# A change to a kernel

A Trainium2 kernel in raw Bass. Each change is traced through the code before it is run; then its result is given, and at the end why.

## The inputs

From the reference program:

~~~python
D_MODEL = 1024
BATCH = 1
SEQ = 1024
DEPTH = 1
DEC_BATCH = 8
DEC_SEQ = 4
PAST_LEN = 1024
PAGE_SIZE = 128
HEAD_DIM = 64
N_HEADS_A = D_MODEL // HEAD_DIM
D_ATTN = N_HEADS_A * HEAD_DIM
DILATED_BRANCHES = ((128, 1), (512, 4), (2048, 16))
MAX_WINDOW = max(w for w, _ in DILATED_BRANCHES)
BLK = 128
ATTN_SCALE = HEAD_DIM ** -0.5
N_BUCKETS = 32
MAX_EXACT = N_BUCKETS // 2
MAX_DISTANCE = MAX_WINDOW
SSM_HEAD_DIM = 64
N_HEADS_S = D_MODEL // SSM_HEAD_DIM
D_SSM = N_HEADS_S * SSM_HEAD_DIM
SSM_GROUPS = 2
D_STATE = 128
CONV_WIDTH = 4
CONV_DIM = D_SSM + 2 * SSM_GROUPS * D_STATE
SSD_CHUNK = 128
D_MIX = D_ATTN + D_SSM
D_IN_PROJ = 3 * D_ATTN + D_SSM + CONV_DIM + N_HEADS_S
D_FF = 4 * D_MODEL
EPS = 1e-6
kernel_name = 'hymba_dilated_ssd_decoder_step'
_drawn_inputs = setup_inputs
def setup_inputs(seed: int = 0) -> dict:
    key = jax.random.key(seed)
    ks = jax.random.split(key, 24)
    nrm = jax.random.normal
    win_buf = min(MAX_WINDOW, PAST_LEN)
    def gain(k, n):
        return 1.0 + 0.05 * nrm(k, (DEPTH, n), jnp.float32)
    dt0 = jnp.exp(jax.random.uniform(ks[12], (DEPTH, N_HEADS_S), jnp.float32, math.log(1e-3), math.log(1e-1)))
    return {
        'x_prompt': nrm(ks[0], (BATCH, SEQ, D_MODEL), jnp.float32),
        'x_sample': nrm(ks[1], (DEC_BATCH, DEC_SEQ, D_MODEL), jnp.float32),
        'cache_attn_k': nrm(ks[2], (DEPTH, DEC_BATCH, win_buf, N_HEADS_A, HEAD_DIM), jnp.float32),
        'cache_attn_v': nrm(ks[3], (DEPTH, DEC_BATCH, win_buf, N_HEADS_A, HEAD_DIM), jnp.float32),
        'state_conv': nrm(ks[4], (DEPTH, DEC_BATCH, CONV_WIDTH - 1, CONV_DIM), jnp.float32),
        'state_ssm': 0.1 * nrm(ks[5], (DEPTH, DEC_BATCH, N_HEADS_S, SSM_HEAD_DIM, D_STATE), jnp.float32),
        'norm_mix': gain(ks[6], D_MODEL),
        'w_in': nrm(ks[7], (DEPTH, D_MODEL, D_IN_PROJ), jnp.float32) * D_MODEL ** -0.5,
        'q_norm': gain(ks[8], HEAD_DIM),
        'k_norm': gain(ks[9], HEAD_DIM),
        'rel_bias': 0.5 * nrm(ks[10], (N_BUCKETS, N_HEADS_A), jnp.float32),
        'conv_w': nrm(ks[11], (DEPTH, CONV_WIDTH, CONV_DIM), jnp.float32) * CONV_WIDTH ** -0.5,
        'conv_b': 0.01 * nrm(ks[13], (DEPTH, CONV_DIM), jnp.float32),
        'dt_bias': dt0 + jnp.log(-jnp.expm1(-dt0)),
        'a_log': jnp.log(jax.random.uniform(ks[14], (DEPTH, N_HEADS_S), jnp.float32, 1.0, 16.0)),
        'd_skip': 1.0 + 0.1 * nrm(ks[15], (DEPTH, N_HEADS_S), jnp.float32),
        'ssm_norm': gain(ks[16], D_SSM),
        'w_out': nrm(ks[17], (DEPTH, D_MIX, D_MODEL), jnp.float32) * D_MIX ** -0.5,
        'norm_ffn': gain(ks[18], D_MODEL),
        'w_up': nrm(ks[19], (DEPTH, D_MODEL, D_FF), jnp.float32) * D_MODEL ** -0.5,
        'w_down': nrm(ks[20], (DEPTH, D_FF, D_MODEL), jnp.float32) * D_FF ** -0.5,
    }
def setup_inputs(seed=0):
    import zlib
    import numpy as np
    out = dict(_drawn_inputs(seed))
    spreads = {}
    factors = {'q_norm': 8.0, 'conv_b': 2.808}
    for name, (base, spread) in spreads.items():
        noise = np.random.default_rng([zlib.crc32(name.encode()), seed]).standard_normal(out[name].shape)
        drawn = base * np.exp(spread * noise) if base else spread * noise
        out[name] = jnp.asarray(drawn.astype(out[name].dtype))
    for name, factor in factors.items():
        out[name] = (out[name] * factor).astype(out[name].dtype)
    return out
~~~

## The kernel

This version passes the check below. Parts that the changes do not touch are left out, as marked.

~~~python
import math
from contextlib import ExitStack, contextmanager
import numpy as np
import concourse.bass as bass
from concourse import mybir
from concourse.alu_op_type import AluOpType as ALU
ACT = mybir.ActivationFunctionType
F32 = mybir.dt.float32
F32R = mybir.dt.float32r
AX = mybir.AxisListType.X
P = 128
D = 1024
KD = D // P
SEQ = 1024
NT = SEQ // P
NB_DEC, T_DEC = 8, 4
NS = NB_DEC * T_DEC
NTOK = SEQ + NS
NPAD = SEQ + P
PAST = 1024
HD = 64
NH = D // HD
NPAIR = NH // 2
XBC = 1536
NSTATE = 128
WIDTH = 4
# ... lines 27 to 29 left out
START = 1
NEG = -1e30
BRANCHES = ((128, 1), (512, 4), (2048, 16))
NBUCKET = 32
LMAX = PAST + T_DEC - 1
LLEN = LMAX + P
FAR = P
DENSE = 512
NKEY = FAR + DENSE + T_DEC
VT = (FAR + DENSE) // P
# ... lines 40 to 45 left out
C_IDENT, C_UPPER, C_LOWER, C_ONES, C_HEADONE = 0, P, 2 * P, 3 * P, 4 * P
C_UPPER_S, C_LOWER_S = 5 * P, 5 * P + NS
C_BMASK = C_LOWER_S + NS
C_BROW = C_BMASK + NB_DEC * NS
C_DIAG = C_BROW + NB_DEC
C_SEL = C_DIAG + D
C_END = C_SEL + T_DEC
def shape_constants():
    c = np.zeros((P, C_END), np.float32)
    r = np.arange(P)
    c[:, C_IDENT:C_IDENT + P] = np.eye(P)
    c[:, C_UPPER:C_UPPER + P] = r[:, None] <= r[None, :]
    c[:, C_LOWER:C_LOWER + P] = r[:, None] > r[None, :]
    c[:, C_ONES:C_ONES + P] = 1.0
    c[:, C_HEADONE:C_HEADONE + P] = r[:, None] // HD == r[None, :] // HD
    s = np.arange(NS)
    same = s[:, None] // T_DEC == s[None, :] // T_DEC
    c[:NS, C_UPPER_S:C_UPPER_S + NS] = same & (s[:, None] <= s[None, :])
    c[:NS, C_LOWER_S:C_LOWER_S + NS] = same & (s[:, None] > s[None, :])
# ... lines 65 to 73 stand in the diff
    exact = NBUCKET // 2
    df = np.maximum(dist, 1).astype(np.float32)
    top = max(w for w, _ in BRANCHES)
    large = exact + (np.log(df / np.float32(exact)) / np.float32(math.log(top / exact))
                     * np.float32(NBUCKET - exact)).astype(np.int32)
    bucket = np.where(dist < exact, np.maximum(dist, 0), np.minimum(large, NBUCKET - 1))
    out = np.zeros((NBUCKET + 1, LLEN), np.float32)
    out[bucket, np.arange(LLEN)] = 1.0
    count = sum(((dist >= 0) & (dist <= w) & (dist % d == 0)).astype(np.int32) for w, d in BRANCHES)
    out[NBUCKET] = np.where(count > 0, np.log(np.maximum(count, 1)), NEG)
    return out
class Kit:
    def __init__(self, nc, stack, dram):
        self.nc, self.stack = nc, stack
        self.dram = dram
        self.const = stack.enter_context(nc.sbuf_tensor("const", [P, C_END], F32))
        self.part_stack, self.unprimed = None, []
        self.const_loaded = self.sems("const_loaded")
        self.skewed = self.sems("bias_skewed")
    def sems(self, name, n=1):
        made = [(self.part_stack or self.stack).enter_context(self.nc.semaphore(f"{name}{i}")) for i in range(n)]
        if self.part_stack:
            self.part_sems += made
            self.unprimed += made
        return made if n > 1 else made[0]
    @contextmanager
    def part(self):
# ... lines 101 to 117 left out
    def settle(self, eng):
        eng.sem_inc(self.settled[eng.engine], 1)
    def c(self, start, width, rows=P):
        return self.const[0:rows, start:start + width]
# ... lines 122 to 137 left out
def distance_table(kit):
    nc, dram = kit.nc, kit.dram
    with ExitStack() as mem:
        onehot = mem.enter_context(nc.sbuf_tensor("onehot", [NBUCKET + 1, LLEN], F32))
        bias = mem.enter_context(nc.sbuf_tensor("bias_aug", [NBUCKET + 1, NH], F32))
        table = mem.enter_context(nc.sbuf_tensor("table", [NH, LLEN], F32))
        acc = mem.enter_context(nc.psum_tensor("table_ps", [P, 3 * 512], F32))
        loaded, made, copied, stored = (kit.sems(f"dist_{n}") for n in ("loaded", "made", "copied", "stored"))
        ones_set = kit.sems("dist_ones")
        with nc.Block() as block:
# ... lines 148 to 151 left out
            def _(sp):
                sp.dma_start(onehot[:], dram["onehot"]).then_inc(loaded, 16)
                sp.dma_start(bias[0:NBUCKET, :], dram["rel_bias"]).then_inc(loaded, 16)
                sp.wait_ge(copied, START + 1)
                sp.dma_start(dram["table"], table[:]).then_inc(stored, 16)
                sp.wait_ge(stored, START + 16)
                table_of, rows = dram["table"].tensor, dram["bias_rows"].rearrange("(h p) c -> h p c", h=NH)
                sp.dma_start(rows, bass.AP(table_of, LMAX - (NT - 1) * P, [[LLEN, NH], [-1, P], [1, SEQ]])
                             ).then_inc(kit.skewed, 16)
                rows = dram["bias_sample"].rearrange("(h t) c -> h t c", h=NH)
# ... lines 162 to 183 left out
def rms_split(kit, name, x, loads, gain, x_hi, x_lo):
    nc = kit.nc
    with ExitStack() as mem:
        sq = mem.enter_context(nc.sbuf_tensor(f"{name}_sq", [P, 2, NTOK], F32))
        rinv = mem.enter_context(nc.sbuf_tensor(f"{name}_rinv", [P, NTOK], F32))
        u = mem.enter_context(nc.sbuf_tensor(f"{name}_u", [P, 2, NTOK], F32))
        eps = mem.enter_context(nc.sbuf_tensor(f"{name}_eps", [P, 1], F32))
        acc = mem.enter_context(nc.psum_tensor(f"{name}_ps", [P, 3 * 512], F32))
        loaded = kit.sems(f"{name}_loaded", KD)
        squared, summed = kit.sems(f"{name}_squared", 2), kit.sems(f"{name}_summed", 2)
        rooted, inverted = kit.sems(f"{name}_rooted"), kit.sems(f"{name}_inverted")
# ... lines 195 to 242 left out
def project(kit, x_hi, x_lo, gains):
    nc, dram = kit.nc, kit.dram
    NQ, NX, NZ = QK_TILES, XBC_TILES, Z_TILES
    with ExitStack() as mem:
        def sb(n, s, d=F32):
            return mem.enter_context(nc.sbuf_tensor(n, s, d))
# ... lines 249 to 259 left out
        acc = [mem.enter_context(nc.psum_tensor(f"proj_ps{j}", [P, 3 * 512], F32)) for j in range(2)]
        ssq = [mem.enter_context(nc.psum_tensor(f"proj_ss{j}", [P, 512], F32)) for j in range(2)]
        w_loaded, w_hi_made, w_split = (kit.sems(f"w_{n}", 2) for n in ("loaded", "hi", "split"))
# ... lines 263 to 265 left out
        inverted, normed = kit.sems("qk_inverted", 2), kit.sems("qk_normed", 2)
        gained = kit.sems("qk_gained", 2)
        stored = kit.sems("proj_stored", 2)
        small = kit.sems("proj_small")
        zeroed = kit.sems("proj_zeroed")
# ... lines 271 to 275 left out
        with nc.Block() as block:
# ... lines 277 to 299 left out
            def _(pe):
                def main(n, j):
                    pe.wait_ge(w_split[j], START + n + 1)
                    pe.wait_ge(freed[j], START + n)
                    for k in range(KD):
                        for wt, xt in ((w_hi, x_hi), (w_hi, x_lo), (w_lo, x_hi)):
                            for c, w in GROUPS:
                                first = k == 0 and wt is w_hi and xt is x_hi
                                last = k == KD - 1 and wt is w_lo
# ... lines 309 to 334 left out
            def _(act):
                act.wait_ge(zeroed, START + 4)
                with act.Fori(0, NQ // 2) as i:
                    for j in range(2):
# ... lines 339 to 344 left out
                        for g, (c, w) in enumerate(GROUPS):
# ... lines 346 to 348 left out
                            act.activation(rinv[:, j, c:c + w], ssq[s][:, 0:w], ACT.Sqrt, bias=eps[:],
                                           scale=1.0 / HD).then_inc(rooted[s], 1)
# ... lines 351 to 353 left out
                with act.Fori(0, pairs) as i:
                    for j in range(2):
# ... lines 356 to 369 left out
                        act.activation(out[:, j, :], raw[:, j, :], ACT.Silu,
                                       bias=tap[:, j, WIDTH:WIDTH + 1]).then_inc(activated[j], 1)
# ... lines 372 to 439 left out
def project_tokens(kit, x_hi, x_lo):
    nc, dram = kit.nc, kit.dram
    NTT = NT + 1
    NV = D + NH
    with ExitStack() as mem:
        def sb(n, s, d=F32):
            return mem.enter_context(nc.sbuf_tensor(n, s, d))
# ... lines 447 to 450 left out
        bias = sb("dt_bias", [P, NH])
        acc = [mem.enter_context(nc.psum_tensor(f"v_ps{j}", [P, 3 * 512], F32)) for j in range(2)]
        w_loaded, w_hi_made, w_split = (kit.sems(f"wv_{n}", 2) for n in ("loaded", "hi", "split"))
        made, v_copied, dt_copied, stored = (kit.sems(f"v_{n}", 2) for n in ("made", "copied", "dt", "stored"))
        small, soft, dt_stored = kit.sems("dt_small"), kit.sems("dt_soft"), kit.sems("dt_stored")
        with nc.Block() as block:
# ... lines 457 to 473 left out
            def _(pe):
                for t in range(NTT):
# ... lines 476 to 479 left out
                    for k in range(KD):
                        if t == 0:
                            pe.wait_ge(w_split[k % 2], START + k // 2 + 1)
                        tok = slice(t * P, (t + 1) * P)
# ... lines 484 to 529 left out
def attend_prompt(kit):
    nc, dram = kit.nc, kit.dram
# ... lines 532 to 541 left out
    with ExitStack() as mem:
        def sb(n, s, d=F32):
            return mem.enter_context(nc.sbuf_tensor(n, s, d))
        q_raw, k_raw, v_raw = sb("att_q", [P, 2, 2, SEQ]), sb("att_k", [P, 2, 2, SEQ]), sb("att_v", [P, 2, NT, P])
        q_two = sb("att_q2", [P, 2, 2, SEQ], F32R)
        k_hi, k_lo = sb("att_khi", [P, 2, 2, SEQ], F32R), sb("att_klo", [P, 2, 2, SEQ], F32R)
        v_hi, v_lo = sb("att_vhi", [P, 2, NT, P], F32R), sb("att_vlo", [P, 2, NT, P], F32R)
        bias = sb("att_bias", [P, 2, 2, SEQ])
        logits, probs = sb("att_s", [P, 2, SEQ]), sb("att_p", [P, 2, SEQ])
        p_hi, p_lo = sb("att_pThi", [P, 2, NT, P], F32R), sb("att_pTlo", [P, 2, NT, P], F32R)
        top, neg, den, rden = (sb(f"att_{n}", [P, 2, 1]) for n in ("max", "negmax", "den", "rden"))
        oT = sb("att_oT", [P, 2, SEQ])
        s_ps = [mem.enter_context(nc.psum_tensor(f"att_s_ps{j}", [P, 1024], F32)) for j in range(2)]
        t_ps = [mem.enter_context(nc.psum_tensor(f"att_t_ps{j}", [P, 512], F32)) for j in range(2)]
        pv_ps = [mem.enter_context(nc.psum_tensor(f"att_pv_ps{j}", [P, 512], F32)) for j in range(2)]
        loaded, stored, pair_done = (kit.sems(f"att_{n}", 2) for n in ("loaded", "stored", "pair"))
        cast, split, prepared = (kit.sems(f"att_{n}", 2) for n in ("cast", "split", "prepared"))
        scored, biased, negated, exped = (kit.sems(f"att_{n}", 2) for n in ("scored", "biased", "negated", "exped"))
        inverted, normed = kit.sems("att_inverted", 2), kit.sems("att_normed", 2)
        flipped, hi_kept, lo_kept = (kit.sems(f"att_{n}", 2) for n in ("flipped", "hi", "lo"))
        multiplied, o_kept = kit.sems("att_multiplied", 2), kit.sems("att_okept", 2)
# ... lines 563 to 569 left out
        with nc.Block() as block:
            @block.sync
            def _(sp):
                sp.wait_ge(kit.skewed, 16 * (1 + 2 * T_DEC))
                with sp.Fori(0, NPAIR // 2) as i:
                    for jp in range(2):
                        pair = 2 * i + jp
                        sp.wait_ge(pair_done[jp], START + i)
                        for h in range(2):
                            for half in range(2):
                                rows = slice(half * HD, (half + 1) * HD)
# ... lines 581 to 602 left out
            def _(pe):
                def score(i, n):
                    jp, m, qt, h = items[n]
                    j = m % 2
                    if qt == 0 and h == 0:
                        pe.wait_ge(prepared[jp], START + i + 1)
                    pe.wait_ge(biased[j], START + nth(i, m))
                    for c in range(0, (qt + 1) * P, 512):
                        w = min(512, (qt + 1) * P - c)
                        q = q_two[:, jp, h, qt * P:(qt + 1) * P]
                        pe.matmul(s_ps[j][:, c:c + w], q, k_hi[:, jp, h, c:c + w], start=True, stop=False)
                        mm = pe.matmul(s_ps[j][:, c:c + w], q, k_lo[:, jp, h, c:c + w], start=False, stop=True)
                    mm.then_inc(scored[j], 1)
                def turn(i, n):
                    j = items[n][1] % 2
                    pe.wait_ge(normed[j], START + nth(i, items[n][1]) + 1)
                    for pn, b0, nb in pieces[n]:
                        s = pn % 2
                        pe.wait_ge(lo_kept[s], START + nth_piece(i, pn))
                        for b in range(nb):
                            mm = pe.transpose(t_ps[s][:, b * P:(b + 1) * P],
                                              probs[:, j, (b0 + b) * P:(b0 + b + 1) * P], kit.c(C_IDENT, P))
                        mm.then_inc(flipped[s], 1)
                def values(i, n):
                    jp, m, qt, h = items[n]
                    j = m % 2
                    pe.wait_ge(o_kept[j], START + nth(i, m))
                    cols = slice(h * HD, (h + 1) * HD)
                    for pn, b0, nb in pieces[n]:
                        pe.wait_ge(lo_kept[pn % 2], START + nth_piece(i, pn) + 1)
                        for b in range(b0, b0 + nb):
                            out = pv_ps[j][0:HD, 0:P]
                            pe.matmul(out, v_hi[:, jp, b, cols], p_hi[:, j, b, :], start=(b == 0), stop=False)
                            pe.matmul(out, v_hi[:, jp, b, cols], p_lo[:, j, b, :], start=False, stop=False)
                            mm = pe.matmul(out, v_lo[:, jp, b, cols], p_hi[:, j, b, :], start=False, stop=(b == qt))
                    mm.then_inc(multiplied[j], 1)
# ... lines 639 to 647 left out
            def _(dve):
                def bias_max(i, n):
# ... lines 650 to 656 left out
                    dve.tensor_tensor_reduce(out=logits[:, j, 0:w], in0=s_ps[j][:, 0:w],
                                             in1=bias[:, jp, h, SEQ - w:SEQ], scale=1.0, scalar=-3e38,
                                             op0=ALU.add, op1=ALU.max,
                                             accum_out=top[:, j, :]).then_inc(biased[j], 1)
                    dve.wait_ge(biased[j], START + nth(i, m) + 1)
                    dve.tensor_scalar(neg[:, j, :], top[:, j, :], -1.0, None, ALU.mult).then_inc(negated[j], 1)
                def normalise(i, n):
                    _, m, qt, _ = items[n]
                    j, w = m % 2, (qt + 1) * P
                    dve.wait_ge(exped[j], START + nth(i, m) + 1)
                    dve.reciprocal(rden[:, j, :], den[:, j, :]).then_inc(inverted[j], 1)
                    dve.wait_ge(inverted[j], START + nth(i, m) + 1)
                    dve.tensor_scalar(probs[:, j, 0:w], probs[:, j, 0:w], rden[:, j, :], None,
                                      ALU.mult).then_inc(normed[j], 1)
                def keep_low(i, n):
                    m = items[n][1]
                    j = m % 2
                    for pn, b0, nb in pieces[n]:
                        s = pn % 2
                        dve.wait_ge(hi_kept[s], START + nth_piece(i, pn) + 1)
                        dve.tensor_tensor(p_lo[:, j, b0:b0 + nb, :].rearrange("p b q -> p (b q)"), t_ps[s][:, 0:nb * P],
                                          p_hi[:, j, b0:b0 + nb, :].rearrange("p b q -> p (b q)").bitcast(F32),
                                          ALU.subtract).then_inc(lo_kept[s], 1)
                with dve.Fori(0, NPAIR // 2) as i:
                    for bm, nm, lo in steps(2, 1, 0):
# ... lines 682 to 685 left out
                        if lo is not None:
                            keep_low(i, lo)
            @block.scalar
            def _(act):
                def cast_pair(i, jp):
                    act.wait_ge(loaded[jp], START + LOADS * 16 * (i + 1))
                    act.activation(k_hi[:, jp], k_raw[:, jp], ACT.Copy)
                    act.activation(v_hi[:, jp], v_raw[:, jp], ACT.Copy)
                    act.activation(q_two[:, jp], q_raw[:, jp], ACT.Copy).then_inc(cast[jp], 1)
                def exponent(i, n):
                    _, m, qt, _ = items[n]
                    j, w = m % 2, (qt + 1) * P
                    act.wait_ge(negated[j], START + nth(i, m) + 1)
                    if n >= 2:
                        for pn, _, _ in pieces[n - 2]:
                            act.wait_ge(flipped[pn % 2], START + nth_piece(i, pn) + 1)
                    else:
                        act.wait_ge(flipped[0], START + SLOT_PIECES * i)
                        act.wait_ge(flipped[1], START + SLOT_PIECES * i)
                    act.activation(probs[:, j, 0:w], logits[:, j, 0:w], ACT.Exp, bias=neg[:, j, :],
                                   accum_out=den[:, j, :]).then_inc(exped[j], 1)
                def keep_high(i, n):
                    m = items[n][1]
                    j = m % 2
                    for k, (pn, b0, nb) in enumerate(pieces[n]):
                        act.wait_ge(flipped[pn % 2], START + nth_piece(i, pn) + 1)
                        if k == 0:
                            act.wait_ge(multiplied[j], START + nth(i, m))
                        act.activation(p_hi[:, j, b0:b0 + nb, :].rearrange("p b q -> p (b q)"),
                                       t_ps[pn % 2][:, 0:nb * P], ACT.Copy).then_inc(hi_kept[pn % 2], 1)
                def keep_out(i, n):
                    jp, m, qt, h = items[n]
                    j = m % 2
                    act.wait_ge(multiplied[j], START + nth(i, m) + 1)
                    if qt == 0 and h == 0:
                        act.wait_ge(stored[jp], START + 16 * i)
                    act.activation(oT[h * HD:(h + 1) * HD, jp, qt * P:(qt + 1) * P], pv_ps[j][0:HD, 0:P],
                                   ACT.Copy).then_inc(o_kept[j], 1)
                    if qt == NT - 1 and h == 1:
                        act.wait_ge(o_kept[j], START + nth(i, m) + 1)
                        act.sem_inc(pair_done[jp], 1)
                        act.dma_start(dram["mix"][bass.ds((2 * i + jp) * P, P), 0:SEQ], oT[:, jp, :]).then_inc(stored[jp], 16)
                def body(i, last):
                    for n, (hi, ex, out) in enumerate(steps(0, 2, -1)):
                        if n == N // 4:
                            cast_pair(i, 1)
                        if n == 3 * N // 4 and not last:
                            cast_pair(i + 1, 0)
                        if hi is not None:
                            keep_high(i, hi)
                        if ex is not None:
                            exponent(i, ex)
                        if out is not None:
                            keep_out(i, out)
                cast_pair(0, 0)
                with act.Fori(0, NPAIR // 2 - 1) as i:
                    body(i, False)
                body(NPAIR // 2 - 1, True)
                for jp in range(2):
                    act.wait_ge(stored[jp], START + 16 * (NPAIR // 2))
# ... lines 746 to 775 stand in the diff
                qk = dram["qk"].rearrange("(f p) t -> p f t", p=P)
                sp.dma_start(q_all[:], qk[:, 0:NPAIR, SEQ:NTOK]).then_inc(common, 16)
                sp.dma_start(k_new[:], qk[:, NPAIR:2 * NPAIR, SEQ:NTOK]).then_inc(common, 16)
                sp.dma_start(bias[:], dram["bias_sample"]).then_inc(common, 16)
# ... lines 780 to 909 stand in the diff
    nc, dram = kit.nc, kit.dram
    HG = NH // 2
    with ExitStack() as mem:
        def sb(n, s, d=F32):
            return mem.enter_context(nc.sbuf_tensor(n, s, d))
        def ps(n, w):
            return mem.enter_context(nc.psum_tensor(n, [P, w], F32))
        xbc, zT, dt = sb("ssd_xbc", [P, 2, XBC_TILES, P]), sb("ssd_z", [P, 2, KD, P]), sb("ssd_dt", [P, 2, NH])
        dta, decays = sb("ssd_dta", [P, NH]), sb("ssd_decays", [P, 3, NH])
        x_tok, xdt, xw = sb("ssd_x", [P, D]), sb("ssd_xdt", [P, D]), sb("ssd_xw", [P, D])
        b_tok, cb = sb("ssd_btok", [P, 2 * P]), sb("ssd_cb", [P, 2, P])
        steps, mixm = sb("ssd_steps", [P, 2, 4, P]), sb("ssd_m", [P, 4, 4, P])
        y, yT, state = sb("ssd_y", [P, D]), sb("ssd_yT", [P, 2, KD, P]), sb("ssd_state", [P, D])
        skipped = sb("ssd_skip", [P, KD, P])
        turn_ps, misc_ps, seg_ps = ps("ssd_turn", D), ps("ssd_misc", 512), ps("ssd_seg", 512)
        in_ps, off_ps = ps("ssd_in", D), ps("ssd_off", D)
        loaded = kit.sems("ssd_loaded", 2)
        (zeroed, dta_made, x_turned, bcb_made, sums_made, sums_exp, x_kept, xdt_made, xw_made, btok_kept, cb_masked,
         steps_made, seg_made, seg_exp, mix_made, in_made, off_made, y_scaled, y_summed, y_turned, skip_made, y_skipped,
         state_made, state_decayed, state_summed) = (kit.sems(f"ssd_{n}") for n in (
             "zeroed", "dta_done", "xturned", "bcb", "sums", "sumsexp", "xkept", "xdtdone", "xwdone", "btokkept",
# ... lines 931 to 933 left out
        stored, state_stored = kit.sems("ssd_stored", 2), kit.sems("ssd_ststored")
        def heads(ap):
            return ap.rearrange("p (h c) -> p h c", h=NH)
        def per_head(ap, w=HD):
            return ap.unsqueeze(2).broadcast_to([P, ap.shape[1], w])
        with nc.Block() as block:
            @block.sync
            def _(sp):
                def load(i, j):
                    sp.wait_ge(gated[j], START + i)
                    cols = bass.ds((2 * i + j) * P, P)
                    sp.dma_start(xbc[:, j], dram["xbc"][:, cols].rearrange("(f p) t -> p f t", p=P)).then_inc(loaded[j], 16)
                    sp.dma_start(zT[:, j], dram["z"][:, cols].rearrange("(f p) t -> p f t", p=P)).then_inc(loaded[j], 16)
                    sp.dma_start(dt[:, j, :], dram["dt"][cols, :]).then_inc(loaded[j], 16)
                def store(i, j):
                    sp.wait_ge(gated[j], START + i + 1)
                    sp.dma_start(dram["mix"][D:2 * D, bass.ds((2 * i + j) * P, P)].rearrange("(f p) t -> p f t", p=P),
                                 yT[:, j]).then_inc(stored[j], 16)
                load(0, 0)
                with sp.Fori(0, NT // 2 - 1) as i:
# ... lines 954 to 960 left out
                for j in range(2):
                    sp.wait_ge(stored[j], START + 16 * (NT // 2))
            @block.tensor
            def _(pe):
                with pe.Fori(0, NT // 2) as i:
                    for j in range(2):
# ... lines 967 to 969 left out
                        for f in range(KD):
                            mm = pe.transpose(turn_ps[:, f * P:(f + 1) * P], xbc[:, j, f, :], kit.c(C_IDENT, P))
# ... lines 972 to 974 left out
                        for g in range(2):
                            pe.transpose(misc_ps[:, g * P:(g + 1) * P], xbc[:, j, KD + g, :], kit.c(C_IDENT, P))
# ... lines 977 to 982 left out
                        for s, m in enumerate((C_UPPER, C_LOWER, C_ONES)):
# ... lines 984 to 986 left out
                        pe.wait_ge(zeroed, START + 1)
# ... lines 988 to 1112 left out
def scan_sample(kit, neg_a, skip):
    nc, dram = kit.nc, kit.dram
    with ExitStack() as mem:
        def sb(n, s, d=F32):
            return mem.enter_context(nc.sbuf_tensor(n, s, d))
# ... lines 1118 to 1130 left out
        loaded, state_loaded = kit.sems("ss_loaded"), kit.sems("ss_stloaded", 2)
# ... lines 1132 to 1135 left out
        owned, off_made, off_summed, state_made, total_exp, decayed, updated, state_stored = (
            kit.sems(f"ss_{n}", 2) for n in ("owned", "offd", "offs", "std", "totd", "dec", "upd", "sts"))
        finish = kit.sems("ss_finish")
        y_turned, stored = kit.sems("ss_yturned"), kit.sems("ss_stored")
        def heads(ap):
            return ap.rearrange("p (h c) -> p h c", h=NH)
        def per_head(ap, rows, w=HD):
# ... lines 1143 to 1291 left out
    nc, dram = kit.nc, kit.dram
    KM = 2 * KD
    with ExitStack() as mem:
        def sb(n, s, d=F32):
            return mem.enter_context(nc.sbuf_tensor(n, s, d))
        m_hi, m_lo = sb("mix_hi", [P, KM, NTOK], F32R), sb("mix_lo", [P, KM, NTOK], F32R)
        eps = sb("mix_eps", [P, 1])
        loaded, hi_made, split = (kit.sems(f"mix_{n}", 2) for n in ("loaded", "hi", "split"))
        squared, summed = kit.sems("mix_squared", 2), kit.sems("mix_summed", 2)
        rooted, inverted = kit.sems("mix_rooted"), kit.sems("mix_inverted")
# ... lines 1302 to 1372 left out
            w_loaded, w_hi_made, w_split, w_used = (kit.sems(f"wo_{n}", 2) for n in ("loaded", "hi", "split", "used"))
# ... lines 1374 to 1424 left out
    nc, dram = kit.nc, kit.dram
    with ExitStack() as mem:
        def sb(n, s, d=F32):
            return mem.enter_context(nc.sbuf_tensor(n, s, d))
# ... lines 1429 to 1432 left out
        w_loaded, w_hi_made, w_split = (kit.sems(f"wf_{n}", 2) for n in ("loaded", "hi", "split"))
        w_used = kit.sems("wf_used", 2)
        up_made, relued, squared, hi_made, split = (kit.sems(f"ff_{n}", 2) for n in ("up", "relu", "sq", "hi", "split"))
        down_made, added = kit.sems("ff_down", 2), kit.sems("ff_added", 2)
        stored = kit.sems("ff_stored")
# ... lines 1438 to 1545 left out
    nc, dram = kit.nc, kit.dram
    loaded, made = kit.sems("param_loaded"), kit.sems("param_made")
# ... lines 1548 to 1570 left out
        kit = Kit(nc, stack, dram)
# ... lines 1572 to 1647 left out
    arrays, dram = {}, {}
    for name, a in lay_out(inputs).items():
        arrays[f"in_{name}"] = a
        dram[name] = nc.dram_tensor(f"in_{name}", a.shape, F32, kind="ExternalInput").ap()
    for name, shape in _OUTS.items():
        dram[name] = nc.dram_tensor(f"out_{name}", shape, F32, kind="ExternalOutput").ap()
    for name, shape in _SCRATCH.items():
        dram[name] = nc.dram_tensor(f"tmp_{name}", shape, F32).ap()
# ... lines 1656 to 1672 left out
    return tuple(np.ascontiguousarray(o) for o in outs)
~~~

## The check

Each version is built for the chip and then run in the instruction-level simulator with its race detector on. The run must end, and the outputs must be finite and agree with the reference within bounds. A version can fail by a data race, a semaphore race, a deadlock, NaN or inf, wrong values, a read of memory that it has not written, or a refusal by the build. The simulator fills memory that was never written with NaN and refuses most reads of bytes that still belong to an earlier tile.

## Change 1, to the kernel above

~~~diff
--- before.py
+++ after.py
@@ -65,9 +65,9 @@
     for b in range(NB_DEC):
         c[:, C_BMASK + b * NS:C_BMASK + (b + 1) * NS] = (s // T_DEC == b)[None, :]
         c[:NS, C_BROW + b] = s // T_DEC == b
-    ht = np.arange(NH * T_DEC)
-    c[:len(ht), C_DIAG:C_DIAG + D] = ht[:, None] // T_DEC == np.arange(D)[None, :] // HD
-    c[:len(ht), C_SEL:C_SEL + T_DEC] = ht[:, None] % T_DEC == np.arange(T_DEC)[None, :]
+    ht = r % (NH * T_DEC)
+    c[:, C_DIAG:C_DIAG + D] = ht[:, None] // T_DEC == np.arange(D)[None, :] // HD
+    c[:, C_SEL:C_SEL + T_DEC] = ht[:, None] % T_DEC == np.arange(T_DEC)[None, :]
     return c
 def distance_constants():
     dist = LMAX - np.arange(LLEN)
@@ -746,30 +746,46 @@
 def attend_sample(kit):
     nc, dram = kit.nc, kit.dram
     R = NH * T_DEC
+    LAST = NB_DEC // 2 - 1
+    VD = 2
     with ExitStack() as mem:
         def sb(n, s, d=F32):
             return mem.enter_context(nc.sbuf_tensor(n, s, d))
-        kT, v = sb("sa_k", [P, 2, NPAIR, NKEY]), sb("sa_v", [P, 2, VT, D])
+        kT = sb("sa_k", [P, 2, NPAIR, NKEY])
+        v_raw = sb("sa_v", [P, 2, VT, D])
+        v_hi, v_lo = sb("sa_vhi", [P, 2, VT, D], F32R), sb("sa_vlo", [P, VT, D], F32R)
         v_new = sb("sa_vnew", [T_DEC, 2, D])
         q_all, k_new = sb("sa_q", [P, NPAIR, NS]), sb("sa_knew", [P, NPAIR, NS])
         q_diag = sb("sa_qdiag", [P, 2, NPAIR, R])
         bias = sb("sa_bias", [R, NKEY])
-        logits, probs = sb("sa_s", [R, 2, NKEY]), sb("sa_p", [R, 2, NKEY])
-        turned, turned_new = sb("sa_pT", [P, 2, VT, R]), sb("sa_pTn", [T_DEC, 2, R])
+        logits, probs = sb("sa_s", [R, NKEY]), sb("sa_p", [R, 2, NKEY])
+        turned, turned_new = sb("sa_pT", [P, 2, VT, 2 * R], F32R), sb("sa_pTn", [T_DEC, 2, 2 * R])
         top, neg, den, rden = (sb(f"sa_{n}", [R, 2, 1]) for n in ("max", "negmax", "den", "rden"))
-        own, o_tok = sb("sa_own", [R, 2, D]), sb("sa_o", [T_DEC, 2, D])
+        own = sb("sa_own", [P, D])
         oT = sb("sa_oT", [P, KD, NS])
         s_ps = mem.enter_context(nc.psum_tensor("sa_s_ps", [P, 1024], F32))
         t_ps = mem.enter_context(nc.psum_tensor("sa_t_ps", [P, 512], F32))
         pv_ps = mem.enter_context(nc.psum_tensor("sa_pv_ps", [P, 1024], F32))
-        o_ps = mem.enter_context(nc.psum_tensor("sa_o_ps", [P, 1024], F32))
-        ot_ps = mem.enter_context(nc.psum_tensor("sa_ot_ps", [P, 512], F32))
-        loaded, placed = kit.sems("sa_loaded", 2), kit.sems("sa_placed", 2)
+        o_ps = mem.enter_context(nc.psum_tensor("sa_o_ps", [P, 512], F32))
+        k_loaded, v_loaded, placed = (kit.sems(f"sa_{n}", 2) for n in ("kloaded", "vloaded", "placed"))
         common, zeroed, placing = kit.sems("sa_common"), kit.sems("sa_zeroed"), kit.sems("sa_placing")
+        v_cast, v_split_dve, v_split_pool = (kit.sems(f"sa_{n}", 2) for n in ("vcast", "vsplitd", "vsplitp"))
         scored, biased, negated, exped = (kit.sems(f"sa_{n}", 2) for n in ("scored", "biased", "negated", "exped"))
-        flipped, turned_done, multiplied = (kit.sems(f"sa_{n}", 2) for n in ("flipped", "turned", "multiplied"))
-        inverted, owned, gathered, copied = (kit.sems(f"sa_{n}", 2) for n in ("inverted", "owned", "gathered", "copied"))
-        o_turned, o_kept, stored = kit.sems("sa_oturned"), kit.sems("sa_okept"), kit.sems("sa_stored")
+        inverted, normed = kit.sems("sa_inverted", 2), kit.sems("sa_normed", 2)
+        flipped, hi_kept, lo_kept = (kit.sems(f"sa_{n}", 2) for n in ("flipped", "hi", "lo"))
+        multiplied, owned, gathered, o_kept = (kit.sems(f"sa_{n}", 2) for n in
+                                               ("multiplied", "owned", "gathered", "okept"))
+        stored = kit.sems("sa_stored")
+        def batches(eng, body):
+            with eng.Fori(0, LAST) as i:
+                for j in range(2):
+                    body(i, j, False)
+            for j in range(2):
+                body(LAST, j, j == 1)
+        def ahead(i, j):
+            return (i + 1, 0) if j else (i, 1)
+        def before(i, j):
+            return (0, i + 1) if j else (1, i)
         with nc.Block() as block:
             @block.sync
             def _(sp):
@@ -780,130 +796,176 @@
                 with sp.Fori(0, NB_DEC // 2) as i:
                     for j in range(2):
                         b = 2 * i + j
+                        sp.wait_ge(scored[j], START + i)
+                        sp.dma_start(kT[:, j, :, 0:FAR + DENSE], dram["cache_k"][bass.ds(b, 1)]
+                                     .rearrange("o p (f t) -> p (o f) t", f=NPAIR)).then_inc(k_loaded[j], 16)
+                        sp.wait_ge(v_split_dve[j], START + i)
+                        sp.wait_ge(v_split_pool[j], START + i)
+                        sp.dma_start(v_raw[:, j], dram["cache_v"][bass.ds(b, 1)]
+                                     .rearrange("o p (t c) -> p (o t) c", t=VT)).then_inc(v_loaded[j], 16)
                         sp.wait_ge(multiplied[j], START + i)
-                        sp.dma_start(kT[:, j, :, 0:FAR + DENSE], dram["cache_k"][bass.ds(b, 1)]
-                                     .rearrange("o p (f t) -> p (o f) t", f=NPAIR)).then_inc(loaded[j], 16)
-                        sp.dma_start(v[:, j], dram["cache_v"][bass.ds(b, 1)]
-                                     .rearrange("o p (t c) -> p (o t) c", t=VT)).then_inc(loaded[j], 16)
-                        sp.dma_start(v_new[:, j, :], dram["v"][bass.ds(b * T_DEC + SEQ, T_DEC), :]).then_inc(loaded[j], 16)
+                        sp.dma_start(v_new[:, j, :], dram["v"][bass.ds(b * T_DEC + SEQ, T_DEC), :]
+                                     ).then_inc(v_loaded[j], 16)
             @block.gpsimd
             def _(pool):
+                def place(i, j):
+                    tok = bass.ds((2 * i + j) * T_DEC, T_DEC)
+                    pool.wait_ge(scored[j], START + i)
+                    pool.tensor_copy(kT[:, j, :, FAR + DENSE:], k_new[:, :, tok]).then_inc(placing, 1)
+                    for h in range(2):
+                        pool.wait_ge(placing, START + 2 * (2 * i + j) + h + 1)
+                        rows = q_diag[h * HD:(h + 1) * HD, j]
+                        cols = bass.AP(rows.tensor, rows.offset + h * T_DEC,
+                                       [list(rows.ap[0]), [R + 2 * T_DEC, NPAIR], [1, T_DEC]])
+                        pool.tensor_copy(cols, q_all[h * HD:(h + 1) * HD, :, tok]).then_inc(
+                            placed[j] if h else placing, 1)
+                    pool.wait_ge(placed[j], START + i + 1)
+                def split(i, j):
+                    pool.wait_ge(v_cast[j], START + i + 1)
+                    s, n = before(i, j)
+                    pool.wait_ge(multiplied[s], START + n)
+                    pool.tensor_tensor(v_lo[:, VD:VT, :], v_raw[:, j, VD:VT, :], v_hi[:, j, VD:VT, :].bitcast(F32),
+                                       ALU.subtract).then_inc(v_split_pool[j], 1)
                 kit.prime(pool)
+                pool.memset(turned_new[:], 0.0).then_inc(zeroed, 1)
+                pool.wait_ge(zeroed, START + 1)
                 pool.memset(q_diag[:], 0.0).then_inc(zeroed, 1)
-                pool.wait_ge(zeroed, START + 1)
+                pool.wait_ge(zeroed, START + 2)
                 pool.wait_ge(common, START + 48)
-                with pool.Fori(0, NB_DEC // 2) as i:
+                for j in range(2):
+                    place(0, j)
+                with pool.Fori(0, LAST) as i:
                     for j in range(2):
-                        tok = bass.ds((2 * i + j) * T_DEC, T_DEC)
-                        pool.wait_ge(scored[j], START + i)
-                        pool.tensor_copy(kT[:, j, :, FAR + DENSE:], k_new[:, :, tok]).then_inc(placing, 1)
-                        for h in range(2):
-                            pool.wait_ge(placing, START + 2 * (2 * i + j) + h + 1)
-                            rows = q_diag[h * HD:(h + 1) * HD, j]
-                            cols = bass.AP(rows.tensor, rows.offset + h * T_DEC,
-                                           [list(rows.ap[0]), [R + 2 * T_DEC, NPAIR], [1, T_DEC]])
-                            pool.tensor_copy(cols, q_all[h * HD:(h + 1) * HD, :, tok]).then_inc(
-                                placed[j] if h else placing, 1)
-                        pool.wait_ge(placed[j], START + i + 1)
+                        split(i, j)
+                        place(i + 1, j)
+                for j in range(2):
+                    split(LAST, j)
             @block.tensor
             def _(pe):
-                with pe.Fori(0, NB_DEC // 2) as i:
-                    for j in range(2):
-                        pe.wait_ge(loaded[j], START + 48 * (i + 1))
-                        pe.wait_ge(placed[j], START + i + 1)
-                        if j:
-                            pe.wait_ge(biased[0], START + i + 1)
-                        else:
-                            pe.wait_ge(biased[1], START + i)
-                        for f in range(NPAIR):
-                            for c, w in ((0, 512), (512, NKEY - 512)):
-                                mm = pe.matmul(s_ps[0:R, c:c + w], q_diag[:, j, f, :], kT[:, j, f, c:c + w],
-                                               start=(f == 0), stop=(f == NPAIR - 1))
-                        mm.then_inc(scored[j], 1)
-                        pe.wait_ge(exped[j], START + i + 1)
-                        if j:
-                            pe.wait_ge(turned_done[0], START + i + 1)
-                        else:
-                            pe.wait_ge(turned_done[1], START + i)
-                        kit.settle(pe)
+                def score(i, j):
+                    pe.wait_ge(k_loaded[j], START + 16 * (i + 1))
+                    pe.wait_ge(placed[j], START + i + 1)
+                    s, n = before(i, j)
+                    pe.wait_ge(biased[s], START + n)
+                    for f in range(NPAIR):
+                        for c, w in ((0, 512), (512, NKEY - 512)):
+                            mm = pe.matmul(s_ps[0:R, c:c + w], q_diag[:, j, f, :], kT[:, j, f, c:c + w],
+                                           start=(f == 0), stop=(f == NPAIR - 1))
+                    mm.then_inc(scored[j], 1)
+                def turn(i, j):
+                    pe.wait_ge(normed[j], START + i + 1)
+                    s, n = before(i, j)
+                    pe.wait_ge(lo_kept[s], START + n)
+                    kit.settle(pe)
+                    for t in range(VT):
+                        pe.transpose(t_ps[:, t * R:(t + 1) * R], probs[:, j, t * P:(t + 1) * P],
+                                     kit.c(C_IDENT, R, R))
+                    pe.transpose(t_ps[0:T_DEC, VT * R:(VT + 1) * R], probs[:, j, VT * P:NKEY],
+                                 kit.c(C_IDENT, R, R)).then_inc(flipped[j], 1)
+                def values(i, j):
+                    pe.wait_ge(lo_kept[j], START + i + 1)
+                    pe.wait_ge(v_split_dve[j], START + i + 1)
+                    pe.wait_ge(v_split_pool[j], START + i + 1)
+                    s, n = before(i, j)
+                    pe.wait_ge(owned[s], START + n)
+                    for c in (0, 512):
                         for t in range(VT):
-                            pe.transpose(t_ps[:, t * R:(t + 1) * R], probs[:, j, t * P:(t + 1) * P],
-                                         kit.c(C_IDENT, R, R))
-                        pe.transpose(t_ps[0:T_DEC, VT * R:(VT + 1) * R], probs[:, j, VT * P:NKEY],
-                                     kit.c(C_IDENT, R, R)).then_inc(flipped[j], 1)
-                        pe.wait_ge(turned_done[j], START + i + 1)
-                        if j:
-                            pe.wait_ge(owned[0], START + i + 1)
-                        else:
-                            pe.wait_ge(owned[1], START + i)
-                        for c in (0, 512):
-                            for t in range(VT):
-                                pe.matmul(pv_ps[0:R, c:c + 512], turned[:, j, t, :], v[:, j, t, c:c + 512],
-                                          start=(t == 0), stop=False)
-                            mm = pe.matmul(pv_ps[0:R, c:c + 512], turned_new[:, j, :], v_new[:, j, c:c + 512],
-                                           start=False, stop=True)
-                        mm.then_inc(multiplied[j], 1)
-                        pe.wait_ge(owned[j], START + i + 1)
-                        if j:
-                            pe.wait_ge(copied[0], START + i + 1)
-                        else:
-                            pe.wait_ge(copied[1], START + i)
-                        kit.settle(pe)
-                        for c in (0, 512):
-                            mm = pe.matmul(o_ps[0:T_DEC, c:c + 512], kit.c(C_SEL, T_DEC, R), own[:, j, c:c + 512],
-                                           start=True, stop=True)
-                        mm.then_inc(gathered[j], 1)
-                        pe.wait_ge(copied[j], START + i + 1)
-                        if j:
-                            pe.wait_ge(o_kept, START + 2 * i + 1)
-                        else:
-                            pe.wait_ge(o_kept, START + 2 * i)
-                        kit.settle(pe)
-                        for f in range(KD):
-                            mm = pe.transpose(ot_ps[:, f * T_DEC:(f + 1) * T_DEC], o_tok[:, j, f * P:(f + 1) * P],
-                                              kit.c(C_IDENT, T_DEC, T_DEC))
-                        mm.then_inc(o_turned, 1)
+                            for k, part in enumerate((v_hi[:, j], v_lo)):
+                                pe.matmul(pv_ps[:, c:c + 512], turned[:, j, t, :], part[:, t, c:c + 512],
+                                          start=(t == 0 and k == 0), stop=False)
+                        mm = pe.matmul(pv_ps[:, c:c + 512], turned_new[:, j, :], v_new[:, j, c:c + 512],
+                                       start=False, stop=True)
+                    mm.then_inc(multiplied[j], 1)
+                def gather(i, j):
+                    pe.wait_ge(owned[j], START + i + 1)
+                    pe.wait_ge(o_kept[j], START + i)
+                    for f in range(KD):
+                        c = (j * KD + f) * T_DEC
+                        mm = pe.matmul(o_ps[:, c:c + T_DEC], own[:, f * P:(f + 1) * P], kit.c(C_SEL, T_DEC),
+                                       start=True, stop=True)
+                    mm.then_inc(gathered[j], 1)
+                def step(i, j, last):
+                    if not last:
+                        score(*ahead(i, j))
+                    values(i, j)
+                    if not last:
+                        turn(*ahead(i, j))
+                    gather(i, j)
+                score(0, 0)
+                turn(0, 0)
+                batches(pe, step)
             @block.vector
             def _(dve):
+                def softmax(i, j):
+                    dve.wait_ge(scored[j], START + i + 1)
+                    s, n = before(i, j)
+                    dve.wait_ge(exped[s], START + n)
+                    kit.settle(dve)
+                    dve.tensor_tensor_reduce(out=logits[:], in0=s_ps[0:R, 0:NKEY], in1=bias[:], scale=1.0,
+                                             scalar=-3e38, op0=ALU.add, op1=ALU.max,
+                                             accum_out=top[:, j, :]).then_inc(biased[j], 1)
+                    dve.wait_ge(biased[j], START + i + 1)
+                    dve.tensor_scalar(neg[:, j, :], top[:, j, :], -1.0, None, ALU.mult).then_inc(negated[j], 1)
+                    dve.wait_ge(exped[j], START + i + 1)
+                    dve.reciprocal(rden[:, j, :], den[:, j, :]).then_inc(inverted[j], 1)
+                    dve.wait_ge(inverted[j], START + i + 1)
+                    dve.tensor_scalar(probs[:, j, :], probs[:, j, :], rden[:, j, :], None,
+                                      ALU.mult).then_inc(normed[j], 1)
+                def keep_low(i, j):
+                    dve.wait_ge(hi_kept[j], START + i + 1)
+                    dve.tensor_tensor(turned[:, j, :, R:2 * R], t_ps[:, 0:VT * R].rearrange("p (t r) -> p t r", t=VT),
+                                      turned[:, j, :, 0:R].bitcast(F32), ALU.subtract).then_inc(lo_kept[j], 1)
+                def step(i, j, last):
+                    dve.wait_ge(v_cast[j], START + i + 1)
+                    s, n = before(i, j)
+                    dve.wait_ge(multiplied[s], START + n)
+                    dve.tensor_tensor(v_lo[:, 0:VD, :], v_raw[:, j, 0:VD, :], v_hi[:, j, 0:VD, :].bitcast(F32),
+                                      ALU.subtract).then_inc(v_split_dve[j], 1)
+                    if not last:
+                        softmax(*ahead(i, j))
+                    dve.wait_ge(multiplied[j], START + i + 1)
+                    s, n = before(i, j)
+                    dve.wait_ge(gathered[s], START + n)
+                    dve.tensor_tensor(own[:], pv_ps[:], kit.c(C_DIAG, D), ALU.mult).then_inc(owned[j], 1)
+                    if not last:
+                        keep_low(*ahead(i, j))
+                    dve.wait_ge(gathered[j], START + i + 1)
+                    dve.tensor_copy(oT[:, :, bass.ds((2 * i + j) * T_DEC, T_DEC)],
+                                    o_ps[:, j * KD * T_DEC:(j + 1) * KD * T_DEC].rearrange("p (f t) -> p f t", f=KD)
+                                    ).then_inc(o_kept[j], 1)
                 dve.wait_ge(common, START + 48)
-                with dve.Fori(0, NB_DEC // 2) as i:
-                    for j in range(2):
-                        dve.wait_ge(scored[j], START + i + 1)
-                        dve.wait_ge(exped[j], START + i)
-                        kit.settle(dve)
-                        dve.tensor_tensor_reduce(out=logits[:, j, :], in0=s_ps[0:R, 0:NKEY], in1=bias[:], scale=1.0,
-                                                 scalar=-3e38, op0=ALU.add, op1=ALU.max,
-                                                 accum_out=top[:, j, :]).then_inc(biased[j], 1)
-                        dve.wait_ge(biased[j], START + i + 1)
-                        dve.tensor_scalar(neg[:, j, :], top[:, j, :], -1.0, None, ALU.mult).then_inc(negated[j], 1)
-                        dve.wait_ge(exped[j], START + i + 1)
-                        dve.reciprocal(rden[:, j, :], den[:, j, :]).then_inc(inverted[j], 1)
-                        dve.wait_ge(inverted[j], START + i + 1)
-                        dve.wait_ge(multiplied[j], START + i + 1)
-                        dve.wait_ge(gathered[j], START + i)
-                        dve.scalar_tensor_tensor(out=own[:, j, :], in0=pv_ps[0:R, :], scalar=rden[:, j, :],
-                                                 in1=kit.c(C_DIAG, D, R), op0=ALU.mult, op1=ALU.mult).then_inc(owned[j], 1)
-                        dve.wait_ge(o_turned, START + 2 * i + j + 1)
-                        dve.tensor_copy(oT[:, :, bass.ds((2 * i + j) * T_DEC, T_DEC)],
-                                        ot_ps[:, 0:KD * T_DEC].rearrange("p (f t) -> p f t", f=KD)).then_inc(o_kept, 1)
+                softmax(0, 0)
+                keep_low(0, 0)
+                batches(dve, step)
             @block.scalar
             def _(act):
-                with act.Fori(0, NB_DEC // 2) as i:
-                    for j in range(2):
-                        act.wait_ge(negated[j], START + i + 1)
-                        act.wait_ge(inverted[j], START + i)
-                        act.wait_ge(flipped[j], START + i)
-                        act.activation(probs[:, j, :], logits[:, j, :], ACT.Exp, bias=neg[:, j, :],
-                                       accum_out=den[:, j, :]).then_inc(exped[j], 1)
-                        act.wait_ge(flipped[j], START + i + 1)
-                        act.wait_ge(multiplied[j], START + i)
-                        act.activation(turned[:, j].rearrange("p t r -> p (t r)"), t_ps[:, 0:VT * R], ACT.Copy)
-                        act.activation(turned_new[:, j, :], t_ps[0:T_DEC, VT * R:(VT + 1) * R],
-                                       ACT.Copy).then_inc(turned_done[j], 1)
-                        act.wait_ge(gathered[j], START + i + 1)
-                        act.wait_ge(o_turned, START + 2 * i + j)
-                        act.activation(o_tok[:, j, :], o_ps[0:T_DEC, :], ACT.Copy).then_inc(copied[j], 1)
-                act.wait_ge(o_kept, START + NB_DEC)
+                def exponent(i, j):
+                    act.wait_ge(negated[j], START + i + 1)
+                    act.wait_ge(flipped[j], START + i)
+                    act.activation(probs[:, j, :], logits[:], ACT.Exp, bias=neg[:, j, :],
+                                   accum_out=den[:, j, :]).then_inc(exped[j], 1)
+                def cast(i, j):
+                    act.wait_ge(v_loaded[j], START + 32 * (i + 1))
+                    act.wait_ge(multiplied[j], START + i)
+                    act.activation(v_hi[:, j], v_raw[:, j], ACT.Copy).then_inc(v_cast[j], 1)
+                def keep_high(i, j):
+                    act.wait_ge(flipped[j], START + i + 1)
+                    act.wait_ge(multiplied[j], START + i)
+                    act.activation(turned_new[:, j, 0:R], t_ps[0:T_DEC, VT * R:(VT + 1) * R], ACT.Copy)
+                    act.activation(turned[:, j, :, 0:R], t_ps[:, 0:VT * R].rearrange("p (t r) -> p t r", t=VT),
+                                   ACT.Copy).then_inc(hi_kept[j], 1)
+                def step(i, j, last):
+                    if not last:
+                        exponent(*ahead(i, j))
+                        cast(*ahead(i, j))
+                        keep_high(*ahead(i, j))
+                act.wait_ge(zeroed, START + 2)
+                exponent(0, 0)
+                cast(0, 0)
+                keep_high(0, 0)
+                batches(act, step)
+                for j in range(2):
+                    act.wait_ge(o_kept[j], START + NB_DEC // 2)
                 act.dma_start(dram["mix"][0:D, SEQ:NTOK].rearrange("(f p) t -> p f t", p=P), oT[:]).then_inc(stored, 16)
                 act.wait_ge(stored, START + 16)
 def scan_prompt(kit, neg_a, skip):
~~~

### Trace

1. Hunks in order.
   - Constants: `C_DIAG` and `C_SEL` now fill 128 rows with period 64.
   - Declarations: `v_raw`, `v_hi`, `v_lo` (one slot); `turned` becomes F32R with 2R = 128 columns; `logits`, `own` and `o_ps` become single; 42 semaphores; helpers `batches`, `ahead`, `before`.
   - SP: separate k, v and v_new loads with separate waits.
   - Pool: zeroes `turned_new`, places one round ahead, splits tiles 2..4 of v.
   - PE: score, turn, values, gather, pipelined.
   - DVE: softmax with normalisation, `keep_low`, its own share of the split, `own`, output copy.
   - ACT: exponent, cast, `keep_high`, final store.

2. Space. NKEY = 644, VT = 5, R = 64. In bytes per partition: kT 41216, v_raw 40960, v_hi 40960, v_lo 20480, v_new 8192, q_all and k_new 2048, q_diag 4096, bias and logits 5152, probs 5152, turned 5120, turned_new 1024, own 4096, oT 1024, small 32, const 7984. The sum is 187536, against about 212992 usable. Persistent small buffers are not printed, but 25 KB remains. PSUM: s_ps 2 banks, t_ps 1, pv_ps 2, o_ps 1, which is 6 of 8.

3. Is the arithmetic still the same? `turned[:, j, t, :]` is [hi | lo], so pv rows 0..63 hold hi·v and rows 64..127 hold lo·v, each with `v_hi` and `v_lo` as moving parts. The new-token matmul uses `turned_new`, whose columns 64..127 were zeroed by Pool. `own = pv_ps * C_DIAG` keeps head `(r % 64)//4`. The gather contracts 128 rows against `C_SEL` and adds hi and lo. Its output is [128 features, 4 tokens], the `oT` layout, at column (j·8+f)·4, at most 60+4 = 64. Normalisation moved from `own` into probs, so `rden` is applied once. The values agree.

4. Are operands legal? The new PSUM readers are DVE and ACT; Pool touches only SBUF. `own` and `keep_low` each take one PSUM and one SBUF input. Each matmul output is 512 or 4 fp32 columns within one bank. `turned` and `v_lo` are F32R written by instructions with F32R outputs, and the bitcast goes on the subtracted operand, the form `p_lo` already takes. The closing F32 matmul of each group adds into fp32 PSUM with `start=False`. Whether the builder objects to Pool writing F32R is not shown; the Trainium skill does not say.

5. First trips, START = 1, tested for a cycle. PE `score(0,0)`: k_loaded[0] ≥ 17, placed[0] ≥ 2, biased[1] ≥ 1. Pool places both slots before any split, so scored[0] = 2. DVE `softmax(0,0)`: exped[1] ≥ 1; biased[0], negated[0] = 2. ACT `exponent(0,0)`: exped[0] = 2; DVE gives normed[0] = 2. PE `turn(0,0)` gives flipped[0] = 2. ACT `cast(0,0)` needs v_loaded[0] ≥ 33: v and v_new were issued on primed waits. Then `keep_high`, hi_kept[0] = 2, and DVE lo_kept[0] = 2.

6. Step (0,0). PE `score(0,1)` needs biased[0] ≥ 2, present. DVE splits after v_cast[0] ≥ 2, then `softmax(0,1)` needs ACT `exponent(0,1)`, which is next on ACT. PE `values(0,0)` needs both splits[0] ≥ 2; Pool's `split(0,0)` follows its two placements. `multiplied[0]` = 2 releases DVE `own`. PE `turn(0,1)` has normed[1] = 2. DVE `keep_low(0,1)` needs `cast(0,1)` on ACT before `keep_high(0,1)`; its loads had only primed waits. `gather(0,0)` then the copy. No cycle.

7. Step (0,1), where SP could block. `score(1,0)` needs k_loaded[0] ≥ 33; SP issues that after scored[0] ≥ 2. placed[0] ≥ 3 comes from Pool after `split(0,0)`. `cast(1,0)` needs v_loaded[0] ≥ 65, whose last part waits on multiplied[0] ≥ 2, already given by `values(0,0)`. PE `values(0,1)` needs only lo_kept[1], splits[1] and owned[0] ≥ 2, none behind `cast(1,0)`. A middle trip repeats this with every number one higher.

8. Last trips. The Fori runs i = 0..2; then `step(3,0)` has ahead (3,1), and `step(3,1)` has `last` true. Pool places through (3,1) and splits (3,0) and (3,1). o_kept[j] reaches 1+4, as ACT's final wait asks. `placing` rises by 2 for each place in the old order, matching 2·(2i+j)+h+1.

9. Single `v_lo`: is it overwritten while PE reads? DVE and Pool both wait `multiplied[before]`: for (0,1) multiplied[0] ≥ 2, for (1,0) multiplied[1] ≥ 2. The halves 0:2 and 2:5 are disjoint. `v_raw[j]` is reloaded only after both splits, and those follow the cast. `v_hi[j]` and `turned[j]` wait on multiplied[j]. `v_new` waits on multiplied[j] too.

10. Single `logits` and s_ps: `softmax` waits exped of the previous batch; `score` waits its biased. t_ps: ACT reads first, DVE reads after hi_kept, and the next `turn` waits lo_kept. ACT's `turned_new` copy precedes the increment on an in-order queue. probs[j] is rewritten after flipped[j], and den[j] after DVE has passed inverted[j].

11. o_ps is now one bank for both j. Can `gather(0,1)` write it while DVE copies columns of j = 0? The PSUM page of the Trainium skill makes any same-bank overlap of two engines an error even at disjoint columns. The gather waits `owned[1]` ≥ 2. On DVE, `own` of (0,1) stands behind the copy of (0,0), and that page calls VectorE's queue strict FIFO; a split and a softmax with its own waits also lie between. Likewise `gather(1,0)` needs owned[0] ≥ 3, behind the copy of (0,1). Each `start=True` clears bits but not data, as the same page states, so earlier columns survive.

12. `own` is single: DVE waits `gathered[before]`, and its previous step waited on that already. pv_ps: `values` waits `owned[before]`.

13. Semaphore ambiguity? k_loaded[j] has one DMA in flight. v_loaded[j] has two, but the wait asks for the full 32, and the next pair starts only after splits that follow the cast's wait. The DMA page's warning about shared counts is thus met. `zeroed` rises in a waited order to 3, and ACT waits for 3 before touching `turned_new`.

14. `settle` is dropped from the gather; its role and the priming code are left out, so that remains open, though attend_prompt's `turn` runs without it. Any other users of `C_DIAG` beyond row 63 would be unprinted.

15. Weighing: no fault was found. The riskiest new access is the shared o_ps bank, closed by `pe.wait_ge(owned[j], START + i + 1)` with DVE order. The forecast is a pass; leftover risk lies in builder rules for F32R on Pool and in that same-engine ordering.

Verdict before the run: it passes the check (chance of passing: 81 in 100).

### Result

The version passed the check.

## Why change 1 passed

A near version was refused by the build:

~~~text
ValueError: only gpsimd can initiate dmas that cast (dtypes that differ, or float32r to float32r), but attempted to cast in_=AP(tensor=DRamTensorHandle(name='in_cache_v', shape=VecI64([8, 128, 5120]), dtype=dt.float32r, base_partition=0, manual_sbuf_range=None, manual_base_name=None, donated_from=None), offset=RuntimeValue(val=BinaryOp(left=RuntimeValue(val=BinaryOp(left=RuntimeValue(val=RegisterHandles(handles=(RegisterHandle(name="SP_SP___fori_4733_i_snap_4736", engine=SP),)), min_val=0, max_val=3, guaranteed_mod_val=0, out_of_modulus=1), right=RuntimeValue(val=2, min_val=2, max_val=2, guaranteed_mod_val=0, out_of_modulus=2), op=mult), min_val=0, max_val=6, guaranteed_mod_val=0, out_of_mod [cut]
~~~

From that version to this one (the hunks that bear on the fault; 4 others are left out):

~~~diff
--- before.py
+++ after.py
@@ -753,5 +753,6 @@
             return mem.enter_context(nc.sbuf_tensor(n, s, d))
         kT = sb("sa_k", [P, 2, NPAIR, NKEY])
-        v_lo, v_hi = sb("sa_v", [P, 2, VT, D], F32R), sb("sa_vhi", [P, 2, VT, D], F32R)
+        v_raw = sb("sa_v", [P, 2, VT, D])
+        v_hi, v_lo = sb("sa_vhi", [P, 2, VT, D], F32R), sb("sa_vlo", [P, VT, D], F32R)
         v_new = sb("sa_vnew", [T_DEC, 2, D])
         q_all, k_new = sb("sa_q", [P, NPAIR, NS]), sb("sa_knew", [P, NPAIR, NS])
@@ -799,7 +800,9 @@
                         sp.dma_start(kT[:, j, :, 0:FAR + DENSE], dram["cache_k"][bass.ds(b, 1)]
                                      .rearrange("o p (f t) -> p (o f) t", f=NPAIR)).then_inc(k_loaded[j], 16)
+                        sp.wait_ge(v_split_dve[j], START + i)
+                        sp.wait_ge(v_split_pool[j], START + i)
+                        sp.dma_start(v_raw[:, j], dram["cache_v"][bass.ds(b, 1)]
+                                     .rearrange("o p (t c) -> p (o t) c", t=VT)).then_inc(v_loaded[j], 16)
                         sp.wait_ge(multiplied[j], START + i)
-                        sp.dma_start(v_lo[:, j], dram["cache_v"][bass.ds(b, 1)]
-                                     .rearrange("o p (t c) -> p (o t) c", t=VT).bitcast(F32R)).then_inc(v_loaded[j], 16)
                         sp.dma_start(v_new[:, j, :], dram["v"][bass.ds(b * T_DEC + SEQ, T_DEC), :]
                                      ).then_inc(v_loaded[j], 16)
~~~

The place most exposed to a break is the value load. The near version made `v_lo` the DMA target, declared `F32R`, and issued the load from SP with `.bitcast(F32R)` on `dram["cache_v"]`. The build's message names that operand, `in_cache_v` with `dtype=dt.float32r`, and states the rule: only gpsimd may start a DMA that casts, and float32r to float32r counts as casting. The DMA skill page agrees: a float32r destination always casts, and casting is SWDGE only.

This version keeps the load plain. `v_raw = sb("sa_v", [P, 2, VT, D])` takes the default F32, and `sp.dma_start(v_raw[:, j], dram["cache_v"][bass.ds(b, 1)]` has no bitcast. The F32R value tiles are written by compute instructions alone: ACT's copy into `v_hi`, then the DVE and Pool subtractions into `v_lo`.

The separate `v_lo` has one slot, so PE could still be reading the previous batch. `dve.wait_ge(multiplied[s], START + n)` and `pool.wait_ge(multiplied[s], START + n)` with `before(i, j)` prevent that. SP reloads `v_raw[j]` only after both splits. What would follow without those two waits is not run.

On a chip. No chip run of this version is shown, and a pass in the simulator leaves that open.

The trace in hindsight. Steps 5 to 11 carried the pass, and step 9 closed the single `v_lo` that the repair introduced. Step 4 checked compute operands only; no step tested the dtypes of the SP load, the point on which the near version fell.

Step 4, "each matmul output is 512 or 4 fp32 columns", is false: `score` also writes NKEY-512 = 132 columns, still inside one bank. Step 7, "every number one higher", is false: the k_loaded target rises by 16 and the v_loaded target by 32. Step 1 is false in saying that `o_ps` becomes single: it was one tensor already, shrinks from two banks to one, and now gives each j its own columns. Step 11's "any same-bank overlap" is too wide: the page measures the error per bank and 32-partition quadrant, and here both engines use all four quadrants.

The byte total 187536, the 42 semaphores and the 6 banks recount correctly. The result settles step 4's doubt about Pool writing F32R and step 14's about the dropped `settle` and any unprinted `C_DIAG` users, for the checker. Steps 5 and 6 rested on unprinted priming, which step 14 left open.

To carry over. When a change introduces float32r operands, check each DMA's source and destination dtype against its issuing engine: an SP load must land in a plain F32 buffer, with compute instructions rounding afterwards. If that adds a single-slot buffer, check that its writers wait for the previous batch's readers.
